# A change to a kernel

A Trainium2 kernel in raw Bass. Each change is traced through the code before it is run; then its result is given, and at the end why.

## The inputs

From the reference program:

~~~python
D_MODEL = 1024
BATCH = 1
SEQ = 1024
DEPTH = 1
CHUNK = 64
N_MEM = 256
RMS_EPS = 1e-6
ATT_HEADS = 16
ATT_KV_HEADS = 2
ATT_HEAD_DIM = 64
ATT_GROUP = ATT_HEADS // ATT_KV_HEADS
ATT_DIM = ATT_HEADS * ATT_HEAD_DIM
KV_DIM = ATT_KV_HEADS * ATT_HEAD_DIM
ATT_WINDOW = 128
WIN_CHUNKS = ATT_WINDOW // CHUNK
BAND = WIN_CHUNKS * CHUNK
NEG_INF = -1e30
RWKV_HEAD = 64
RWKV_HEADS = D_MODEL // RWKV_HEAD
RWKV_DIM = RWKV_HEADS * RWKV_HEAD
LORA_W = 64
LORA_A = 64
LORA_G = 128
RWKV_SHIFT_SIZES = (RWKV_DIM, RWKV_DIM, RWKV_DIM, LORA_W, LORA_A, LORA_G)
RWKV_SHIFT_DIM = 3 * RWKV_DIM + LORA_W + LORA_A + LORA_G
GN_EPS = 64e-5
IN_SIZES = (ATT_DIM, KV_DIM, KV_DIM, RWKV_SHIFT_DIM, D_MODEL, D_MODEL)
D_IN = ATT_DIM + 2 * KV_DIM + RWKV_SHIFT_DIM + 2 * D_MODEL
X_HEADS = 4
X_HEAD_DIM = D_MODEL // X_HEADS
D_FF = 2816
kernel_name = 'hybrid_swa_sinks_rwkv7_macaron_block'
~~~

The reference program's inputs, by name, type and shape:

~~~text
x: float32 [1, 1024, 1024]
mem: float32 [1, 256, 1024]
ffn1_norm: float32 [1, 1024]
ffn1_w_gate: float32 [1, 1024, 2816]
ffn1_w_up: float32 [1, 1024, 2816]
ffn1_w_down: float32 [1, 2816, 1024]
mix_norm: float32 [1, 1024]
w_in: float32 [1, 1024, 6656]
attn_sinks: float32 [1, 16]
rwkv_mu: float32 [1, 3328]
rwkv_w0: float32 [1, 1024]
rwkv_w2: float32 [1, 64, 1024]
rwkv_a0: float32 [1, 1024]
rwkv_a2: float32 [1, 64, 1024]
rwkv_g2: float32 [1, 128, 1024]
rwkv_k_k: float32 [1, 1024]
rwkv_k_a: float32 [1, 1024]
rwkv_r_k: float32 [1, 16, 64]
rwkv_ln_w: float32 [1, 1024]
rwkv_ln_b: float32 [1, 1024]
w_out: float32 [1, 1024, 1024]
cross_norm: float32 [1, 1024]
mem_norm: float32 [1, 1024]
w_cq: float32 [1, 1024, 1024]
w_ckv: float32 [1, 1024, 2048]
w_co: float32 [1, 1024, 1024]
ffn2_norm: float32 [1, 1024]
ffn2_w_gate: float32 [1, 1024, 2816]
ffn2_w_up: float32 [1, 1024, 2816]
ffn2_w_down: float32 [1, 2816, 1024]
final_norm: float32 [1024]
~~~

## The kernel

This version passes the check below. Parts that the changes do not touch are left out, as marked.

~~~python
import concourse.bass as bass
from concourse import mybir
from contextlib import ExitStack
import numpy as np
F32 = mybir.dt.float32
F32R = mybir.dt.float32r
ACT = mybir.ActivationFunctionType
ALU = mybir.AluOpType
AX = mybir.AxisListType
ds = bass.ds
P = 128
SBUF_WORDS = 53200
D = 1024
KT = D // P
T = 1024
HALF = 512
NF = 2816 // P
CH = 64
KEEP_WORDS = 2 * (CH + T) + (T // CH) * P + 2 * T
# ... lines 20 to 49 left out
    where, at = {}, 0
# ... lines 51 to 54 left out
def build(nc, d, out, x_spill, m_spill, h_spill, a_spill, mem_spill):
    table, where = constants()
    ctx = ExitStack()
    with ctx:
        def sem(name):
            return ctx.enter_context(nc.semaphore(name))
        BASE = table.shape[1] + NPAR * KT + 2 + 16 + 2 * 16 + 8 + KT * T + KEEP_WORDS
        arena = ctx.enter_context(nc.sbuf_tensor("arena", [P, BASE], F32))
        opened = []
        work = [None]
        bank = ctx.enter_context(nc.psum_tensor("bank", [P, 8, 512], F32))
        half_parts = [ctx.enter_context(nc.sbuf_tensor(f"half_{part}", [P, KT, HALF], F32R)) for part in PARTS]
        half_panels = [ctx.enter_context(nc.sbuf_tensor(f"panels_{part}", [P, 2, KT, P], F32R)) for part in PARTS]
        FREE = SBUF_WORDS - BASE - 2 * KT * HALF - 2 * 2 * KT * P
        class Region:
            def __init__(self, at):
                self.at = at
            def __call__(self, *dims):
# ... lines 73 to 78 left out
                assert self.at <= BASE + FREE, self.at
# ... lines 80 to 92 left out
        xT = keep(KT, T)
# ... lines 94 to 96 left out
        def open_work(scope):
            work[0] = scope.enter_context(nc.sbuf_tensor(f"work{len(opened)}", [P, FREE], F32))
# ... lines 99 to 106 left out
        class Norm:
# ... lines 108 to 112 left out
            def __init__(self, src, scratch, name, width, dst=None, parts=None, bk=6, acc=None, rows=None,
# ... lines 114 to 117 left out
                self.sq = sq if rows is not None or spots is not None else [scratch(width), scratch(width)]
                self.acc = scratch(width) if acc is None else acc
# ... lines 120 to 122 left out
                Norm.splits += parts is not None
                Norm.square_sums += rows is None
# ... lines 125 to 127 left out
            def value(self, kt):
                return self.sq[kt % len(self.sq)] if self.dst is None else self.dst[:, kt]
            def square(self, act, kt):
                if self.spots is not None:
# ... lines 132 to 137 left out
            def add_square(self, dve, j):
# ... lines 139 to 141 left out
                if self.spots is not None:
# ... lines 143 to 170 left out
            def pool_low(self, pool, tiles=range(0, KT, 2)):
                if self.parts:
                    for kt in tiles:
                        self.subtract_low(pool, nc.gpsimd, kt)
            def subtract_low(self, eng, ops, kt):
                eng.wait_ge(self.high, KT * self.s0 + kt + 1)
                for (high, at, n), (low, _, _) in zip(self.pieces(0), self.pieces(1)):
                    last = ops.tensor_tensor(low[:, kt], self.value(kt)[:, at:at + n], high[:, kt].bitcast(F32),
                                             ALU.subtract)
                last.then_inc(self.low[kt % 2], 1)
# ... lines 181 to 200 left out
            def dve_average(self, dve):
                nb = self.blocks
                if self.rows is None:
# ... lines 204 to 223 left out
            def dve_scale(self, dve, tiles=range(KT)):
                for kt in tiles:
                    if self.parts and kt >= 2 and self.dst is None:
                        self.wait(dve, kt - 2)
                    self.scale_tile(dve, kt)
                    if self.parts and kt > 0 and (kt % 2 == 0 or self.dst is not None):
                        self.subtract_low(dve, nc.vector, kt - 1)
                if self.parts and tiles[-1] == KT - 1:
                    self.subtract_low(dve, nc.vector, KT - 1)
# ... lines 233 to 258 left out
        x_view = x_spill.rearrange("p (k t) -> p k t", t=T)
        s_kept_x = [sem(f"x_kept{n}") for n in range(2)]
        def ffn(done, w_gate, w_up, w_down, norm_name, nrm=None):
            scope = ExitStack()
            RING, STEPS, DOWN_RING, ACT_RING, LATE = 3, 2 * NF, 8, 10, 6
            PRE = 2 * done
            def sem(name):
                ffn_used[done].append(ffn_sems[done].enter_context(nc.semaphore(f"{name}{done}")))
                return ffn_used[done][-1]
            def two_parts(name, *dims):
                return [scope.enter_context(nc.sbuf_tensor(f"{name}_{part}{done}", [P, *dims], F32R))
                        for part in ("high", "low")]
            work[0] = scope.enter_context(nc.sbuf_tensor(f"ffn_work{done}", [P, 4 * HALF], F32))
            region = Region(BASE)
            raw = [Region(RAW0)(KT, 2, 2 * P), Region(xT_at)(KT, 2, 2 * P)]
            s_one = Region(S_ONE)(KT // 2, 2, P)
            post = [region(HALF) for _ in range(3)]
# ... lines 276 to 282 left out
            panel = [raw[0].rearrange("p a b c -> p (a b c)")[:, i * T:(i + 1) * T] for i in range(4)]
# ... lines 284 to 299 left out
            if front:
                flat_tiles = [work[0][:, i * D:(i + 1) * D] for i in range(2)] + [s_one.rearrange("p a b c -> p (a b c)")]
                tiles = [t.rearrange("p (a b) -> p a b", b=P) for t in flat_tiles]
                tiles += [raw[0][:, :, e, P:2 * P] for e in range(2)]
# ... lines 304 to 327 left out
            def block_of(g, name):
                if g < 2:
                    return raw_block(raw[0], MOVED[name] if g else name)
                return raw_block(raw[(g + 1) % 2], name)
# ... lines 332 to 413 left out
            with nc.Block() as block:
                @block.sync
                def _(sp):
                    def load_group(g):
                        for e, src in enumerate((wg, wu)):
                            sp.dma_start(raw[(g + 1) % 2][:, :, e], src[:, :, g * 2 * P:(g + 1) * 2 * P]).then_inc(
                                s_raw[(g + 1) % 2], 16)
                    def load_block(name, sem_loaded):
                        kh, fh = int(name[2]) - 1, int(name[1]) - 1
                        at, to = 2 * P + fh * P, raw_part(raw[0], MOVED[name])
# ... lines 424 to 439 left out
                    def load_rows():
# ... lines 441 to 445 left out
                        def first_weights(i):
                            kts, fh = ((slice(0, 4), 0), (slice(4, KT), 0), (slice(0, KT), 1))[i]
                            for e, src in enumerate((wg, wu)):
                                sp.dma_start(raw[0][:, kts, e, fh * P:(fh + 1) * P],
# ... lines 450 to 530 left out
                def _(pool):
                    def subtract_low(q, src):
                        pool.wait_ge(s_high, lowered(q))
                        high, low = slot(0, q), slot(1, q)
                        nc.gpsimd.tensor_tensor(low, src, high.bitcast(F32), ALU.subtract).then_inc(s_low, 1)
# ... lines 536 to 546 left out
                    for q in range(1 if front else PRE, NQ0):
                        subtract_low(q, block_of(0, FIRST_PANELS[q]))
                        if front and q == 3:
                            nrm[1].pool_root(pool)
                    for g in range(1, GROUPS):
                        for k, name in enumerate(ORDER):
                            subtract_low(panel_index(g, k), weight_of(g, name))
# ... lines 554 to 562 left out
                def _(pe):
                    mm = nc.tensor.matmul
                    def turn_tile(t):
                        pe.wait_ge(s_tile[t % 5], 16 * (t // 5 + 1))
                        for j in range(2):
                            b = TILE_BANKS[t][j]
                            before = {3: 0, 4: 1, 5: 4, 6: 2, 7: 5}.get(t)
                            if before is not None:
# ... lines 571 to 703 left out
                def _(act):
# ... lines 705 to 856 left out
                def _(dve):
# ... lines 858 to 1027 left out
            scope.close()
            return nxt
        ffn_sems, ffn_used = [ExitStack(), ExitStack()], [[], []]
        w_in = panels(d["w_in"])
        mix_norm = ffn(0, d["w_gate1"], d["w_up1"], d["w_down1"], "ffn1_norm")
        class Space:
            def __init__(self, t, at=0):
                self.t, self.at = t, at
            def __call__(self, *dims):
                n = int(np.prod(dims))
                assert self.at + n <= self.t.shape[1], (self.at, n, self.t.shape)
                v = self.t[:, self.at:self.at + n]
                self.at += n
                if len(dims) == 2:
                    v = v.rearrange("p (a b) -> p a b", a=dims[0])
                elif len(dims) == 3:
                    v = v.rearrange("p (a b c) -> p a b c", a=dims[0], b=dims[1])
                return v
        THREE = ((0, 0), (0, 1), (1, 0))
        kept = Space(arena[:, area_at:BASE])
        hA, pw = half_parts, half_panels
        kd = kept(2, CH + T)
        v_win = kept(T // CH, P)
        uT = kept(T)
        ugT = kept(T)
        kT, v_all, vT_mem = (kept.t[:, at:at + 2 * D].rearrange("p (a b) -> p a b", b=b)
                             for at, b in ((0, NMEM), (2 * (CH + T), D), (2 * (CH + T) + 2 * D, NMEM)))
        w_out, wkv = panels(d["w_out"]), panels(d["w_ckv"])
        shared_sems, shared_used = ExitStack(), []
        def shared():
            own = ExitStack()
            def sem(name):
                shared_used.append(shared_sems.enter_context(nc.semaphore(name)))
                return shared_used[-1]
            hB = [own.enter_context(nc.sbuf_tensor(f"mix_h2_{part}", [P, KT, HALF], F32R)) for part in PARTS]
            third = [own.enter_context(nc.sbuf_tensor(f"third_panel_{part}", [P, KT, P], F32R)) for part in PARTS]
            mem_parts = [own.enter_context(nc.sbuf_tensor(f"mem_{part}", [P, KT, NMEM], F32R)) for part in PARTS]
            space = Space(own.enter_context(nc.sbuf_tensor(
                "shared_work", [P, FREE - 2 * KT * HALF - 2 * KT * NMEM - 2 * KT * P], F32)))
# ... lines 1067 to 1069 left out
            nrm.sq = [space(HALF) for _ in range(2)]
            panel = [space(KT, P) for _ in range(3)]
            vT = space(CH + T)
            raw = space(2, T + 1)
            diff = space(T)
            mem_rows, mem_sq = [space(D) for _ in range(MT)], diff
            mem_sum, mem_mean, mem_root = space(MT), space(MT), space(MT)
            s_pan = [sem(f"shared_panel_loaded{j}") for j in range(3)]
# ... lines 1078 to 1098 left out
            with nc.Block() as block:
                @block.sync
                def _(sp):
                    def load(i):
                        if i >= 3:
                            sp.wait_ge(s_plow, i - 2)
                        name = ROUNDED[i]
                        if name in ("ak0", "ak1"):
                            at = COLS["ak"] + int(name[2]) * CH
                            for e in range(2):
                                sp.dma_start(panel[i % 3][:, :, e * CH:(e + 1) * CH],
                                             w_in[:, :, at:at + CH]).then_inc(s_pan[i % 3], 16)
                            return
                        at = COLS[name]
                        sp.dma_start(panel[i % 3][:], w_in[:, :, at:at + P]).then_inc(s_pan[i % 3], 16)
                    load(0)
                    for t in range(MT):
                        sp.dma_start(mem_rows[t], d["mem"][t * P:(t + 1) * P, :]).then_inc(s_mem, 16)
                    load(1)
                    load(2)
# ... lines 1119 to 1121 left out
                    load(3)
# ... lines 1123 to 1127 left out
                    load(4)
# ... lines 1129 to 1134 left out
                def _(pool):
# ... lines 1136 to 1141 left out
                    nc.gpsimd.memset(raw[:, :, 0:1], 0.0).then_inc(s_pad, 1)
# ... lines 1143 to 1150 left out
                def _(pe):
# ... lines 1152 to 1198 left out
                def _(act):
                    def round_panel(i):
                        act.wait_ge(s_pan[i % 3], LOADED[i])
# ... lines 1202 to 1213 left out
                    dst = [raw[:, 0, 1:], raw[:, 1, 1:], vT[:, CH:], kd[:, 0, CH:], kd[:, 1, CH:]]
# ... lines 1215 to 1242 left out
                def _(dve):
                    def gate_inputs():
                        dve.wait_ge(s_pad, 3)
                        for j, dst in enumerate([uT, ugT]):
                            dve.wait_ge(s_stored, 1 + j)
                            nc.vector.tensor_sub(diff[:], raw[:, j, 0:T], raw[:, j, 1:T + 1]).then_inc(s_mix, 1)
                            dve.wait_ge(s_mix, 2 * j + 1)
                            nc.vector.scalar_tensor_tensor(out=dst[:], in0=diff[:], scalar=par_u[:, j:j + 1],
                                                           in1=raw[:, j, 1:T + 1], op0=ALU.mult,
# ... lines 1252 to 1265 left out
                        nc.vector.scalar_tensor_tensor(out=mem_parts[1][:, kt], in0=mem_bank(kt),
                                                       scalar=gain("mem_norm", kt),
                                                       in1=mem_parts[0][:, kt].bitcast(F32), op0=ALU.mult,
                                                       op1=ALU.subtract).then_inc(s_mlow, 1)
                    for g in range(4):
                        dve.wait_ge(s_vt, g + 1)
                        nc.vector.tensor_copy(v_win[:, 4 * g:4 * g + 4, :].rearrange("p a b -> p (a b)"),
                                              bank[:, V_BANK[g], :]).then_inc(s_vw, 1)
                    dve.wait_ge(s_vw, 4)
            own.close()
# ... lines 1276 to 1285 stand in the diff
            UNITS = ITER * NP
            KV, OUT = UNITS, UNITS + 2 * KT
            ALL = OUT + 2
            mem_in = [hA[w][:, 0:KT // 2].rearrange("p a b -> p (a b)").rearrange("p (a b) -> p a b", b=NMEM)
                      for w in range(2)]
            def points(i):
                if i < ITER - 1:
                    return [NP * (i + 1) + j for j in range(NP - 1)]
                if i == ITER - 1:
                    return [None] + [KV + j for j in range(NP - 2)]
                if i == ITER:
                    return [KV + NP - 1 + j for j in range(NP - 1)]
                return [OUT - 2, OUT - 1]
            def inside(i):
                if i < ITER - 1:
                    return [NP * (i + 2) - 1]
                return [KV + NP - 2] if i == ITER - 1 else list(range(OUT - 6, OUT - 2))
            def stored(i, odd):
                return max(u for u in points(i) if u is not None and u % 2 == odd) + 1
            PIECES = (2, 3, 0, 1)
            DIFFS_FIRST = (ITER - 1,)
            raw = [a(KT, P) for _ in range(2)]
            prob, prob_t = a(NC, P), a(NC, P)
            base, before = ([a(NC, P) for _ in range(2)] for _ in range(2))
            assert a.at == KT * T
            scaled = a2(NC, 2, CH)
# ... lines 1312 to 1320 stand in the diff
            b_tok, k_tok, v_tok = ([a2(NC, CH) for _ in range(2)] for _ in range(3))
            state = a2(PAIRS, 2, CH)
            p1, sa = a2(CH), a2(CH)
            y_sb, yc, ysq = a2(HALF), a2(HALF), a2(HALF)
            mrg = [a2(HALF) for _ in range(2)]
            keep_row, alibi = a2(HALF), a2(P)
            mx, es, den = a2(NC), a2(NC), a2(NC)
            root_in, root, minus_half = a2(4, 2), a2(4, 2), a2(4, 2)
            half = a2(3, PAIRS)
            spread = a2(4, 2, CH)
# ... lines 1331 to 1337 left out
            x_st, z_st = by_chunk(flat(prob_t)[:, 0:HALF]), by_chunk(work[:, HALF:T])
            pend = [a2(NC) for _ in range(2)]
            n_st, n_raw = [by_chunk(work[:, 0:HALF]), by_chunk(flat(prob_t)[:, HALF:T])], by_chunk(t2)
            pex, pinv = ld, cum
            sems = {}
            def S(name):
                if name not in sems:
                    sems[name] = mix_sems.enter_context(nc.semaphore(name))
                return sems[name]
# ... lines 1347 to 1376 left out
            with nc.Block() as block:
                @block.sync
                def _(sp):
                    def load(unit):
                        if unit >= ALL:
                            return
                        if unit >= 4:
                            sp.wait_ge(S("panel_low"), unit - 3)
                        if unit < KV:
                            src = w_in[:, :, col(unit):col(unit) + P]
                        elif unit < OUT:
                            src = wkv[:, :, (unit - KV) * P:(unit - KV + 1) * P]
                        else:
                            src = w_out[:, :, (unit - OUT) * P:(unit - OUT + 1) * P]
                        sp.dma_start(raw[unit % 2][:], src).then_inc(s_raw[unit % 2], 16)
                    def load_piece(q):
                        if q < 2:
                            sp.wait_ge(S("xt_added"), 2 * len(LEVELS) * ITER)
                        else:
                            sp.wait_ge(S("piece_low"), q - 1)
                        for j in range(2):
                            sp.wait_ge(s_mw[j], 16 * (PAIRS // 2))
                        k = 2 * PIECES[q]
# ... lines 1400 to 1405 stand in the diff
                            sp.wait_ge(S("lora_ready"), 2 * i)
                        sp.dma_start(lora[0:CH, 0, :], d["w2"][:, at:at + P]).then_inc(s_lora, 16)
                        sp.dma_start(lora[CH:P, 0, :], d["a2"][:, at:at + P]).then_inc(s_lora, 16)
                        sp.dma_start(lora[:, 1, :], d["g2"][:, at:at + P]).then_inc(s_lora, 16)
                    def write_merged(b):
                        sp.wait_ge(S("merged_ready"), b + 1)
                        at = b % PAIRS * T + b // PAIRS * HALF
                        sp.dma_start(m_spill[:, at:at + HALF], mrg[b % 2][:]).then_inc(s_mw[b % 2], 16)
                    def load_second_half():
                        sp.wait_ge(S("proj_ready"), NP * PAIRS)
# ... lines 1416 to 1422 left out
                            sp.dma_start(mem_in[w].rearrange("p a b -> p (a b)").bitcast(F32), mem_spill[w]).then_inc(
                                s_memin, 16)
                    load(2)
                    load(3)
                    load_lora(0)
                    for used in shared_used:
                        sp.sem_clear(used)
                    for unit in range(4, NP + 2):
                        load(unit)
                    for i in range(ITER + 2):
# ... lines 1433 to 1438 stand in the diff
                            load_piece(3)
                        if i + 1 < ITER:
                            load_lora(i + 1)
                        for j in range(3, NP + 2):
                            load(NP * (i + 1) + j)
                        if i == PAIRS - 2:
                            load_second_half()
                        if i == ITER - 2:
                            load_mem()
                        if i > 1:
                            write_merged(i - 2)
                @block.gpsimd
                def _(pool):
                    G = nc.gpsimd
                    def subtract_panel(unit):
                        pool.wait_ge(S("panel_high"), unit - 1)
                        pool.wait_ge(S("panel_low"), unit - 2)
# ... lines 1456 to 1462 stand in the diff
                        if live:
                            pool.wait_ge(S("proj_stored"), NP * i + 3)
                            if i < PAIRS:
                                G.tensor_copy(zsave[:, :, p:p + 1], zraw[:, :, HALF:HALF + 1]).then_inc(
                                    S("edge_copied"), 1)
                            else:
                                G.tensor_copy(zraw[:, :, 0:1], zsave[:, :, p:p + 1]).then_inc(S("edge_copied"), 1)
                            pool.wait_ge(S("edge_copied"), i + 1)
                            if i > 0:
                                pool.wait_ge(S("rk_ready"), i)
                                pool.wait_ge(S("bonus_used"), i)
                                pool.wait_ge(S("v_tok_ready"), i)
                            for j in range(3):
                                G.tensor_tensor(mixed[j][:], zraw[:, j, 0:HALF], zraw[:, j, 1:1 + HALF],
# ... lines 1477 to 1527 left out
                    for i in range(ITER + 2):
# ... lines 1529 to 1531 left out
                        if i == ITER - 1:
                            subtract_panel(KV + 5)
# ... lines 1534 to 1537 left out
                def _(pe):
# ... lines 1539 to 1543 left out
                    def project(unit, first=0, end=TERMS):
# ... lines 1545 to 1548 left out
                        for term in range(first, end):
# ... lines 1550 to 1552 left out
                            if unit == KV and term == 0:
                                pe.wait_ge(s_memin, 32)
                            dst, src = bank[:, unit % 2, :], hA[hp][:, kt]
                            if unit >= KV:
# ... lines 1557 to 1574 left out
                    def prepare(i):
# ... lines 1576 to 1578 left out
                        units = points(i)
                        def point(j):
                            if j < len(units) and units[j] is not None:
# ... lines 1582 to 1586 left out
                        if live:
                            pe.wait_ge(S("proj_stored"), NP * i + 4)
                            for n in range(NC):
                                at = (window + n) * CH
                                last = heads(two(F2)[:, n, :], q_t[:, n * CH:(n + 1) * CH], kd[:, g, at:at + P])
                            last.then_inc(S("att_scores_ready"), 1)
# ... lines 1593 to 1644 left out
                        if live:
                            seen("prob_t_stored")
                            seen("rk_ready")
# ... lines 1648 to 1656 left out
                    def solve(i):
# ... lines 1658 to 1683 left out
                        def score_slot(s):
                            every = range(NC)
                            if s == 0:
                                seen("rows_ready", 4, 4)
                                seen("oa_ready")
# ... lines 1689 to 1708 left out
                            elif s == 6:
                                seen("n_stored")
                                seen("n_copied")
                                by_heads(F0, lambda n: vm[:, n * CH:(n + 1) * CH], lambda n: c("stack_ident"),
# ... lines 1713 to 1819 left out
                def _(act):
                    A = nc.scalar.activation
                    def round_panel(unit):
                        act.wait_ge(s_raw[unit % 2], 16 * (unit // 2))
                        act.wait_ge(S("proj_ready"), unit - 1)
                        A(pw[0][:, unit % 2], raw[unit % 2], ACT.Copy).then_inc(S("panel_high"), 1)
# ... lines 1826 to 1830 left out
                    def store(unit):
# ... lines 1832 to 1834 left out
                        if unit >= KV:
                            m = unit - KV
                            ins = A(kT[:, m] if m < KT else vT_mem[:, m - KT], src[:, 0:NMEM], ACT.Copy)
                        elif j < 3:
                            if i > 0:
                                act.wait_ge(S("mixed"), 3 * i)
                            ins = A(zraw[:, j, 1:1 + HALF], src, ACT.Copy)
                        elif j == 3:
                            if i > 0:
                                act.wait_ge(S("att_scores_ready"), i)
                            ins = A(q_t[:], src, ACT.Copy)
                        else:
                            if i > 0:
                                act.wait_ge(S("oa_ready") if j == 4 else S("g_gated"), i)
                            ins = A((ga_t, gb_t)[j - 4][:], src, ACT.Tanh, scale=0.5)
                        ins.then_inc(S("proj_stored"), 1)
                    def prepare(i):
# ... lines 1852 to 1857 left out
                        def next_unit(j):
                            if j < len(points(i)) and points(i)[j] is not None:
                                store(points(i)[j])
                                round_panel(points(i)[j] + 2)
# ... lines 1862 to 1864 left out
                        if live:
# ... lines 1866 to 1872 left out
                            seen("mixed", 3, 1)
                            A(t1[:], km[:], ACT.Square, scale=par_of("k_k", p)).then_inc(S("kk_squared"), 1)
                            A(kk[:], km[:], ACT.Copy, scale=par_of("k_k", p)).then_inc(S("kk_unscaled"), 1)
# ... lines 1876 to 1959 left out
                def _(dve):
# ... lines 1961 to 1968 left out
                    def prepare(i):
# ... lines 1970 to 1976 left out
                        def mix(j, mu):
                            seen("diff_ready", 3, j + 1)
                            V.scalar_tensor_tensor(out=mixed[j][:], in0=mixed[j][:], scalar=par_of(mu, p),
                                                   in1=zraw[:, j, 1:1 + HALF], op0=ALU.mult,
                                                   op1=ALU.add).then_inc(S("mixed"), 1)
# ... lines 1982 to 1993 left out
                        if live:
                            made = mark(V.tensor_scalar(alibi[:], c("dist"), c("neg_slope")[:, p:p + 1], None, ALU.mult))
                            seen("att_scores_ready")
# ... lines 1997 to 2028 left out
                            seen("mixed", 3, 3)
                            kp_made = mark(V.scalar_tensor_tensor(out=kp[:], in0=t2[:], scalar=1.0, in1=km[:],
# ... lines 2031 to 2033 left out
                            else:
                                lower_panel(KV + 2)
# ... lines 2036 to 2038 left out
                            V.tensor_tensor(k_ch, by_chunk(kp), by_chunk(pinv), ALU.mult).then_inc(
                                S("rows_ready"), 1)
                            if i < ITER - 1:
                                spread_kk()
                            V.tensor_tensor(cur[:, :, 1, :], by_chunk(rm), by_chunk(pin), ALU.mult).then_inc(
                                S("rows_ready"), 1)
                            V.scalar_tensor_tensor(out=t1[:], in0=rm[:], scalar=par_of("r_k", p), in1=kp[:],
                                                   op0=ALU.mult, op1=ALU.mult).then_inc(S("rk_ready"), 1)
# ... lines 2047 to 2050 left out
                            kk_made = mark(V.tensor_tensor(kk[:], bank[:, F1, :], kk[:], ALU.mult))
                            after(kk_made)
                            made = mark(V.scalar_tensor_tensor(out=t2[:], in0=av[:], scalar=1.0, in1=kk[:],
                                                               op0=ALU.add, op1=ALU.mult))
                            seen("exclusive_ready")
                            V.scalar_tensor_tensor(out=cur[:, :, 0, :], in0=by_chunk(kk), scalar=-1.0,
                                                   in1=by_chunk(pex), op0=ALU.mult, op1=ALU.mult).then_inc(
                                                       S("rows_ready"), 1)
                            after(made)
                            V.scalar_tensor_tensor(out=b_ch, in0=by_chunk(t2), scalar=0.5, in1=by_chunk(pinv),
# ... lines 2061 to 2074 stand in the diff
                        if out:
                            pb = b2 % PAIRS
                            seen_out("var_scale_ready")
                            seen_out("yc_stored")
                            made = mark(V.tensor_tensor(yc[:], bank[:, Y, :], yc[:], ALU.mult))
                            after(made)
                            seen_out("bonus_ready_ln")
                            made = mark(V.scalar_tensor_tensor(out=yc[:], in0=yc[:], scalar=par_of("ln_w", pb),
                                                               in1=bonus[b2 % 2][:], op0=ALU.mult, op1=ALU.add))
                            after(made)
# ... lines 2085 to 2089 left out
                        if live:
                            seen("att_out_ready")
                            if out:
                                seen_out("merged_ready")
                            V.scalar_tensor_tensor(out=oa[i % 2][:], in0=ga_t[:], scalar=1.0, in1=bank[:, F0, :],
                                                   op0=ALU.add, op1=ALU.mult).then_inc(S("oa_ready"), 1)
                            dve.wait_ge(S("proj_stored"), NP * i + 6)
                            seen("g_stored")
                            V.scalar_tensor_tensor(out=g_out[i % 2][:], in0=gb_t[:], scalar=1.0, in1=g_raw[:],
                                                   op0=ALU.add, op1=ALU.mult).then_inc(S("g_gated"), 1)
# ... lines 2100 to 2105 stand in the diff
                        dve.wait_ge(S("panel_high"), unit - 1)
                        dve.wait_ge(S("panel_low"), unit - 2)
                        V.tensor_tensor(pw[1][:, unit % 2], raw[unit % 2], pw[0][:, unit % 2].bitcast(F32),
                                        ALU.subtract).then_inc(S("panel_low"), 1)
                    def lower_piece(q):
                        dve.wait_ge(S("piece_high"), q + 1)
                        dve.wait_ge(S("piece_low"), q)
                        k = 2 * PIECES[q]
                        V.tensor_tensor(hA[1][:, k:k + 2], staged[q % 2], hA[0][:, k:k + 2].bitcast(F32),
                                        ALU.subtract).then_inc(S("piece_low"), 1)
# ... lines 2116 to 2176 left out
                    V.tensor_copy(by_chunk(keep_row), over_chunks(c("keep"))).then_inc(s_zero, 1)
                    dve.wait_ge(s_zero, 4)
                    dve.wait_ge(S("halves_ready"), 3)
                    for i in range(ITER + 2):
                        prepare(i)
                        if i <= ITER:
                            solve(i)
                    dve.wait_ge(S("piece_low"), 4)
            own.close()
            return list(sems.values()), s_mw
# ... lines 2187 to 2199 stand in the diff
            assert r.at <= BASE + own_words
            qh = vT_mem.rearrange("p a b -> p (a b)").rearrange("p (a b) -> p a b", b=T)
            nx = [Norm(xT[:, :, n * HALF:(n + 1) * HALF], rn, "cross_norm", HALF, parts=[[src[0][n]], [src[1][n]]], bk=7)
                  for n in range(2)]
# ... lines 2204 to 2210 stand in the diff
            Q, CO, HEADS_READY = 2 * KT, 2 * KT + 2 * XH, 2 * KT + 2 * XH
            def flat(t):
                return t.rearrange("p a b -> p (a b)")
            def half(t, kt, n):
                return t[:, kt, n * HALF:(n + 1) * HALF]
            def panel_view(k):
                if k < Q:
                    return w_out[:, :, k % KT * P:(k % KT + 1) * P]
                if k < CO:
                    return wq[:, :, (k - Q) * P:(k - Q + 1) * P]
                o = k - CO if k < CO + KT else k - CO - KT + 2
                return w_co[:, :, o * P:(o + 1) * P]
            def load(sp, k):
                if k >= 4:
                    sp.wait_ge(s_wlow, k - 3)
                sp.dma_start(raw[k % 2][:], panel_view(k)).then_inc(s_pan[k % 2], 16)
            def round_high(act, slot, k, pair):
                act.wait_ge(s_pan[slot], pair * 16)
                act.wait_ge(s_ready, k - 1)
                nc.scalar.activation(pw[0][:, slot], raw[slot][:], ACT.Copy).then_inc(s_whigh, 1)
            def subtract_low(eng, slot, k, ops=nc.gpsimd):
                eng.wait_ge(s_whigh, k - 1)
                ops.tensor_tensor(pw[1][:, slot], raw[slot][:], pw[0][:, slot].bitcast(F32),
                                        ALU.subtract).then_inc(s_wlow, 1)
# ... lines 2235 to 2249 left out
            UNITS = [(0, 0), (0, 1), (1, 0), (1, 1)] + [(o, n) for n in range(2) for o in range(2, KT)]
# ... lines 2251 to 2262 left out
                dve.wait_ge(s_ready, k)
                nc.vector.tensor_tensor(half(xT, o, n), bank[:, bk, :], half(xT, o, n), ALU.add).then_inc(s_padd, 1)
            with nc.Block() as block:
                @block.sync
                def _(sp):
                    x_view = x_spill.rearrange("p (k t) -> p k t", t=T)
                    m_view = m_spill.rearrange("p (k t) -> p k t", t=T)
                    def load_x(n, j):
                        sp.dma_start(xT[:, 4 * j:4 * j + 4, n * HALF:(n + 1) * HALF],
                                     x_view[:, 4 * j:4 * j + 4, n * HALF:(n + 1) * HALF]).then_inc(s_x[2 * n + j], 16)
# ... lines 2273 to 2281 stand in the diff
                    load_merged(0)
                    for used in mixer_sems:
                        sp.sem_clear(used)
                    load(sp, 4)
                    load_merged(1)
                    load(sp, 5)
                    load_x(1, 0)
                    load(sp, 6)
                    load_x(1, 1)
                    for k in range(7, Q + 2):
                        load(sp, k)
                    with sp.Fori(1, XH) as i:
                        for t in range(2):
                            sp.wait_ge(s_wlow, i * 2 + (Q + t - 3))
                            sp.dma_start(raw[t][:], wq[:, :, t * P:][:, :, ds(i * NMEM, P)]).then_inc(s_pan[t], 16)
                    for k in range(CO, CO + 4):
                        load(sp, k)
# ... lines 2299 to 2301 left out
                    for k in range(CO + 4, CO + KT + 4):
                        load(sp, k)
# ... lines 2304 to 2310 left out
                    for k in range(CO + KT + 4, FFN_PANEL):
                        load(sp, k)
# ... lines 2313 to 2315 left out
                def _(pe):
# ... lines 2317 to 2451 left out
                def _(pool):
# ... lines 2453 to 2455 left out
                    for k in range(2, Q + 2):
                        if k == KT + 2:
                            nx[0].pool_root(pool)
                        if 4 <= k < KT + 2:
                            for _ in range(2 if k < 6 else 1):
# ... lines 2461 to 2466 left out
                    with pool.Fori(1, XH + 1) as i:
                        for t in range(2):
                            subtract_low(pool, t, i * 2 + (Q + t))
# ... lines 2470 to 2474 left out
                def _(act):
# ... lines 2476 to 2507 left out
                    for k in range(2, Q + 2):
# ... lines 2509 to 2511 left out
                        if 4 <= k < KT + 2:
                            for _ in range(2 if k < 6 else 1):
# ... lines 2514 to 2554 left out
                def _(dve):
# ... lines 2556 to 2568 left out
                        link(V.tensor_reduce(den[:], prob[:], AX.X, ALU.add))
                        link(V.reciprocal(den[:], den[:]))
                        V.tensor_tensor(prob[:], prob[:], den[:].unsqueeze(2).broadcast_to([P, 8, NMEM]),
                                        ALU.mult).then_inc(s_norm, 1)
                    def store_out(i, first_bank):
                        for t in range(2):
                            dve.wait_ge(s_o, i * 2 + (t + 1))
                            b = first_bank + 2 * t
                            V.tensor_scalar(flat(oT[:, ds(i * 2 + t, 1), :]), flat(bank[:, b:b + 2, :]),
                                            1.0, None, ALU.mult).then_inc(s_os, 1)
# ... lines 2579 to 2588 stand in the diff
                            nx[0].add_square(dve, KT - 1)
                        elif k == KT:
                            nx[0].dve_spread(dve)
                        elif KT + 1 <= k < KT + 5:
                            nx[0].dve_scale(dve, range(2 * (k - KT - 1), 2 * (k - KT)))
                    nx[1].add_square(dve, KT - 1)
                    nx[1].dve_spread(dve)
                    nx[1].dve_scale(dve)
                    with dve.Fori(0, LAST) as i:
                        softmax(i)
# ... lines 2599 to 2601 left out
                    for u in range(CLOSE):
# ... lines 2603 to 2606 left out
                        if k < FFN_PANEL:
                            subtract_low(dve, k % 2, k, V)
# ... lines 2609 to 2620 left out
                                nf[1].add_square(dve, i)
                        if KT < u <= KT + 4:
                            dve.wait_ge(s_kept_x[0], 32)
                            nf[0].dve_scale(dve, range(2 * (u - KT - 1), 2 * (u - KT)))
                        if u > KT:
                            nf[1].add_square(dve, u - KT + 2)
                    dve.wait_ge(s_padd, Q + 2 * KT)
                    nf[0].wait(dve, KT - 2)
                    nf[0].wait(dve, KT - 1)
            scope.close()
# ... lines 2631 to 2636 stand in the diff
def kernel(**inputs):
    import concourse.bacc as _bacc
    from concourse.bass_utils import run_bass_kernel_spmd as _run
    def col(v):
        return np.ascontiguousarray(np.reshape(v, (-1, P)).T)
    g = {k: np.asarray(v) for k, v in inputs.items()}
    mu = g["rwkv_mu"][0]
    vec = {"ffn1_norm": g["ffn1_norm"][0], "mix_norm": g["mix_norm"][0], "cross_norm": g["cross_norm"][0],
           "mem_norm": g["mem_norm"][0], "ffn2_norm": g["ffn2_norm"][0], "final_norm": g["final_norm"],
           "mu_r": mu[0:D], "mu_k": mu[D:2 * D], "mu_v": mu[2 * D:3 * D], "w0": g["rwkv_w0"][0],
# ... lines 2647 to 2649 left out
    arrays = {
# ... lines 2651 to 2654 left out
        "w_in": g["w_in"][0], "w2": g["rwkv_w2"][0], "a2": g["rwkv_a2"][0], "g2": g["rwkv_g2"][0],
        "w_out": g["w_out"][0], "w_cq": g["w_cq"][0], "w_ckv": g["w_ckv"][0], "w_co": g["w_co"][0],
# ... lines 2657 to 2662 left out
    out = nc.dram_tensor("out", (T, D), F32, kind="ExternalOutput").ap()
    x_spill = nc.dram_tensor("x_spill", (P, KT * T), F32, kind="Internal").ap()
    m_spill = nc.dram_tensor("m_spill", (P, KT * T), F32, kind="Internal").ap()
# ... lines 2666 to 2670 left out
    return r.results[0]["out"].reshape(1, T, D)
~~~

## The check

Each version is built for the chip and then run in the instruction-level simulator with its race detector on. The run must end, and the outputs must be finite and agree with the reference within bounds. A version can fail by a data race, a semaphore race, a deadlock, NaN or inf, wrong values, a read of memory that it has not written, or a refusal by the build. The simulator fills memory that was never written with NaN and refuses most reads of bytes that still belong to an earlier tile. The race detector takes semaphore waits and drains, with what follows from them, as order. Queue order serves between TensorE's matmuls and transposes, except in the row-tile case below; on another engine it does not order a compute instruction's write after an earlier compute instruction's read, whatever the distance. It also counts as data races, when nothing orders them, two engines on one PSUM bank and 32-partition quadrant, reads included; two matmuls from different row tiles of one tiling mode into one bank and quadrant; and two Pool instructions in which different Q7 cores both read or both write the same 16 partitions, the cores being counted from each operand's start partition. A wait on an engine's compute instruction covers its earlier compute instructions. Most reads of SBUF or PSUM bytes last written under another tensor's name are refused, padding included.

## Change 1, to the kernel above

~~~diff
--- before.py
+++ after.py
@@ -1276,10 +1276,14 @@
         shared()
         ffn_sems[0].close()
         mix_sems = ExitStack()
+        bridge_scope = ExitStack()
+        bridge = bridge_scope.enter_context(nc.sbuf_tensor("bridge", [P, 2, KT, P], F32))
+        s_cross_panel = [sem(f"cross_panel_loaded{j}") for j in range(2)]
         def mixer():
             own = ExitStack()
             a = Space(xT.rearrange("p a b -> p (a b)"))
-            a2 = Space(own.enter_context(nc.sbuf_tensor("mix_work", [P, FREE], F32)))
+            a2 = Space(own.enter_context(nc.sbuf_tensor("mix_work", [P, FREE - 2 * KT * P], F32)))
+            a3 = Space(bridge.rearrange("p a b c -> p (a b c)"))
             ITER = 2 * PAIRS
             PROJ = ["k", "r", "v", "q", "ga", "gb"]
             NP = len(PROJ)
@@ -1312,9 +1316,9 @@
             g_out, oa, bonus = ([a2(HALF) for _ in range(2)] for _ in range(3))
             ar = [a2(NC, 3, CH) for _ in range(2)]
             zraw, zsave = a2(3, HALF + 1), a2(3, PAIRS)
-            q_t, ga_t, gb_t = a2(HALF), a2(HALF), a2(HALF)
+            q_t, ga_t, gb_t, kp = a3(HALF), a3(HALF), a3(HALF), a3(HALF)
             lora = a2(2, P)
-            km, rm, vm, kp = a2(HALF), a2(HALF), a2(HALF), a2(HALF)
+            km, rm, vm = a2(HALF), a2(HALF), a2(HALF)
             mixed = [km, rm, vm]
             ld, cum, pin = a2(HALF), a2(HALF), a2(HALF)
             kk, av, t1, t2, g_raw = a2(HALF), a2(HALF), a2(HALF), a2(HALF), a2(HALF)
@@ -1400,6 +1404,9 @@
                         sp.dma_start(staged[q % 2],
                                      m_spill.rearrange("p (k t) -> p k t", t=T)[:, k:k + 2, 0:HALF]).then_inc(
                                          s_piece[q % 2], 16)
+                    def load_out(o):
+                        sp.dma_start(bridge[:, o - 2],
+                                     w_out[:, :, o * P:(o + 1) * P]).then_inc(s_cross_panel[o % 2], 16)
                     def load_lora(i):
                         at = i % PAIRS * P
                         if i > 0:
@@ -1433,6 +1440,13 @@
                         if i == ITER:
                             load_piece(0)
                             load_piece(1)
+                            sp.wait_ge(S("att_scores_ready"), ITER)
+                            sp.wait_ge(S("oa_ready"), ITER)
+                            sp.wait_ge(S("g_gated"), ITER)
+                            sp.wait_ge(S("rk_ready"), ITER)
+                            sp.wait_ge(S("rows_ready"), 4 * ITER)
+                            load_out(2)
+                            load_out(3)
                         load(NP * (i + 1) + 2)
                         if i > ITER:
                             load_piece(2)
@@ -1456,7 +1470,7 @@
                         G.tensor_tensor(pw[1][:, unit % 2], raw[unit % 2], pw[0][:, unit % 2].bitcast(F32),
                                         ALU.subtract).then_inc(S("panel_low"), 1)
                     def next_panel(i, j):
-                        if i != ITER - 1 and j < len(points(i)) and points(i)[j] is not None:
+                        if i not in (ITER - 1, ITER) and j < len(points(i)) and points(i)[j] is not None:
                             subtract_panel(points(i)[j] + 2)
                     def prepare(i):
                         p, live, out = i % PAIRS, i < ITER, i > 1
@@ -2061,14 +2075,21 @@
                                                    op0=ALU.mult, op1=ALU.mult).then_inc(S("rows_ready"), 1)
                         if i == ITER - 1:
                             lower_panel(KV + 3)
+                        if i == ITER:
+                            lower_panel(KV + 7)
+                            lower_panel(KV + 8)
                         if out:
                             if not live:
                                 store_var()
+                            if i == ITER:
+                                lower_panel(KV + 9)
                             seen_out("var_rooted")
                             V.tensor_copy(spread, root[:].unsqueeze(3).broadcast_to([P, 4, 2, CH])).then_inc(
                                 S("var_spread"), 1)
                         if i == ITER - 1:
                             lower_panel(KV + 4)
+                        if i == ITER:
+                            lower_panel(KV + 10)
                         if i > ITER:
                             lower_piece(2)
                             lower_panel(OUT + 1)
@@ -2100,6 +2121,8 @@
                             seen("bonus_ready")
                             V.tensor_tensor(bonus[i % 2][:], bank[:, F2, :], vm[:], ALU.mult).then_inc(
                                 S("bonus_used"), 1)
+                        if i == ITER:
+                            lower_panel(KV + 11)
                         if i > ITER:
                             lower_piece(3)
                     def lower_panel(unit):
@@ -2187,13 +2210,13 @@
         mixer_sems, s_mw = mixer()
         def cross():
             scope = ExitStack()
-            own_words = FREE - 2 * KT * HALF
+            own_words = FREE - 2 * KT * HALF - 2 * KT * P
             work[0] = scope.enter_context(nc.sbuf_tensor("cross_work", [P, own_words], F32))
             hB = [scope.enter_context(nc.sbuf_tensor(f"cross_h2_{part}", [P, KT, HALF], F32R)) for part in PARTS]
             src = [[hA[w], hB[w]] for w in range(2)]
             r = Region(BASE)
             oT = r(KT, T)
-            raw = [r(KT, P) for _ in range(2)]
+            raw = [bridge[:, j] for j in range(2)]
             vh, mx, den = r(MT, NMEM), r(8), r(8)
             rn = Region(r.at)
             prob, prob_t = r(8, NMEM), r(MT, T)
@@ -2204,7 +2227,7 @@
             s_vtr, s_vst = sem("mem_v_transposed"), sem("mem_v_stored")
             s_merged = [sem(f"merged_reloaded{j}") for j in range(2)]
             s_x = [sem(f"x_reloaded{j}") for j in range(4)]
-            s_pan = [sem(f"cross_panel_loaded{j}") for j in range(2)]
+            s_pan = s_cross_panel
             s_whigh, s_wlow, s_ready = sem("cross_panel_high"), sem("cross_panel_low"), sem("panel_products_ready")
             s_shigh, s_slow, s_padd = sem("source_high"), sem("source_low"), sem("project_added")
             w_co, wq = panels(d["w_co"]), panels(d["w_cq"])
@@ -2273,9 +2296,7 @@
                     def load_merged(j):
                         sp.dma_start(oT[:, 4 * j:4 * j + 4, HALF:T],
                                      m_view[:, 4 * j:4 * j + 4, HALF:T]).then_inc(s_merged[j], 16)
-                    load(sp, 2)
                     load_x(0, 0)
-                    load(sp, 3)
                     load_x(0, 1)
                     for j in range(2):
                         sp.wait_ge(s_mw[j], 16 * PAIRS)
@@ -2579,10 +2600,13 @@
                     dve.sem_inc(s_os, 2)
                     for k in range(Q):
                         n, o = divmod(k, KT)
+                        if k == 0:
+                            subtract_low(dve, k % 2, k + 2, V)
                         if o % 4 == 0:
                             dve.wait_ge(s_x[2 * n + o // 4], 16)
                         add_out(dve, n, o, k % 4, k + 1)
-                        subtract_low(dve, k % 2, k + 2, V)
+                        if k > 0:
+                            subtract_low(dve, k % 2, k + 2, V)
                         if 2 <= o:
                             nx[n].add_square(dve, o - 1)
                         if k == KT - 1:
@@ -2631,6 +2655,7 @@
             return nf
         shared_sems.close()
         nf = cross()
+        bridge_scope.close()
         mix_sems.close()
         ffn(1, d["w_gate2"], d["w_up2"], d["w_down2"], "ffn2_norm", nf)
         ffn_sems[1].close()
~~~

### Trace

1. The hunks, in order.
- Hunk 1 adds `bridge` [P,2,KT,P] F32 and two semaphores `s_cross_panel`. It shrinks `mix_work` by 2·KT·P and adds the space `a3`.
- Hunk 2 moves `q_t, ga_t, gb_t, kp` to `a3`.
- Hunk 3 adds `load_out(o)`: DMA of `w_out` columns into `bridge[:, o-2]`, incrementing `s_cross_panel[o % 2]`.
- Hunk 4 adds five waits and `load_out(2)`, `load_out(3)` to sync at i == ITER.
- Hunk 5 makes Pool's `next_panel` skip i == ITER.
- Hunks 6 and 7 add DVE `lower_panel` for KV+7 to KV+11 at i == ITER.
- Hunks 8 and 9 shrink `cross_work`, place cross `raw` in `bridge`, and take `s_pan` from `s_cross_panel`.
- Hunk 10 drops `load(sp, 2)` and `load(sp, 3)`.
- Hunk 11 puts the k = 0 `subtract_low` before `add_out`.
- Hunk 12 closes `bridge_scope`.

2. Space. `bridge` has 2·8·128 = 2048 words per partition. `mix_work` loses 2048 and gives up four buffers of 512, which is 2048. `a3` fills exactly 2048, so its assert `self.at + n <= self.t.shape[1]` holds. In cross, `own_words` loses 2048 and `r` no longer hands out two 1024-word panels. The total is unchanged in both phases.

3. Scopes. `bridge` opens before `mix_work`, outlives it, and closes after cross's `scope.close()`, so nesting is proper. In cross, `bridge` takes the first 2048 words and `oT` shifts up by 2048. `vh` and what follows keep their old physical places, as does `hB`. Both `bridge[:, j]` and the old `r(KT, P)` are [P, KT, P] views.

4. Names. Is anything in `bridge` read before it is written under that name? ACT's `store` writes `q_t`, `ga_t` and `gb_t` before `proj_stored` releases their readers, and DVE writes `kp` before its `after` waits. The panels reach cross through `bridge` too, so the name is the same across the two blocks.

5. Which mixer tiles does each DMA overwrite? `bridge[:, 0]` is words 0 to 1023, `q_t` and `ga_t`. `bridge[:, 1]` is words 1024 to 2047, `gb_t` and `kp`. The last `q_t` read is PE's score group at i = 15, ending in `att_scores_ready` = 16 = ITER. `ga_t` is last read by the op that increments `oa_ready`, and `gb_t` by the one for `g_gated`. The printed `kp` readers are the `k_ch` product and the `t1` op with `rk_ready`. All of these are waited for at ITER counts, and `rows_ready` at 4·16 = 64 is DVE's fourth row op of i = 15, later than both `kp` reads. A wait on an engine's compute instruction covers its earlier compute instructions, the write of `kp` included. Readers in left-out lines cannot be judged.

6. Can sync's new waits hang? They need only DVE's and PE's `prepare(15)`. The last, `g_gated` = 16, needs `proj_stored` = 96, which is unit 95. Sync loads units KV+2 to KV+7 (98 to 103) in trip i = 15, before it reaches these waits. Already in trip 16, `load_piece(0)` waits for `xt_added` at its full ITER count. The new waits therefore add no dependence on anything sync has yet to load.

7. Panel coverage. `points(16)` is KV+5 to KV+9, so `next_panel` had named KV+7 to KV+11. DVE now lowers KV+7, 8, 9, 10 and 11, once each. `inside(16)` is KV+10 to KV+13, whose successors KV+12 to KV+15 are not named by the changed condition. `lower_panel(u)` waits for `panel_low` u−2, so the chain hands over by exact count from Pool to DVE and back. The slot in `pw[1]` is free because `panel_high` u−1 follows ACT's wait for `proj_ready` u−1.

8. Does DVE block itself in `prepare(16)`? `lower_panel(KV+8)` needs sync to load KV+8, which comes after `load_piece(0)`. Would `xt_added` need DVE's `solve(16)`? PE must project KV+8, in `points(16)`, inside its own `prepare(16)`, before PE's `solve(16)`; in the passing version the same load stood behind the same wait. So that count cannot depend on PE's `solve(16)`, and this cycle is absent.

9. Interleaving with the variance chain. KV+7 and KV+8 are j = 0 and 1, lowered before `store_var`. KV+9 is j = 2, before `var_spread`; KV+10 is j = 3, after it; KV+11 is j = 4, at the end. At ITER−1 DVE lowers KV+3 (j = 2) before `var_spread` and KV+4 (j = 3) after it. If the PE and ACT point positions are the same for non-live trips, the order fits. PE's and ACT's exact points are left out, so a hang here stays possible but has no printed support.

10. Semaphores across blocks. Each `s_cross_panel` gets one 16 in the mixer. The Trainium skill's DMA page says a transfer has landed only at the full 16, and that two in flight should not share a semaphore; here each has its own. They are not in `mixer_sems` or `shared_used`, so no printed clear touches them. They are created while `shared_sems` is still open, so they cannot share its numbers. Cross's first `round_high` has k = 2, slot 0, pair 1, and waits for 16. `load(sp, 4)` waits for `s_wlow` 1, that is, panel 2 rounded and lowered, before it writes `bridge[:, 0]` again and brings the semaphore to 32.

11. Reordered DVE at k = 0. `subtract_low(dve, 0, 2, V)` waits for `s_whigh` 1. ACT's rounding of panel 2 waits for `s_pan[0]` 16 and `s_ready` 1, the first product. `add_out` also waits for `s_ready` 1. The subtraction thus needs nothing from the addition, unless ACT's left-out lines put a wait for `s_padd` before the first rounding. For k = 1 and later the order is as before. `V` already serves the old call.

12. Engine legality. The new DVE ops are SBUF to SBUF on 128 partitions. `lower_panel` has two SBUF inputs, both starting at partition 0, so the quadrant hazard on the Trainium skill's VectorE page does not arise. The new DMAs copy F32 to F32 from the sync queue.

13. Weighing. No printed line gives a race or a wrong slot. The riskiest access is the DMA into `bridge[:, 1]` over `kp` while the mixer still runs; it is closed by `sp.wait_ge(S("rows_ready"), 4 * ITER)` together with `rk_ready` and `g_gated`. The remaining doubt is a cycle through left-out PE or ACT points in `prepare(16)`, or a hidden reader of `kp` or `q_t`. The forecast is a pass.

Verdict before the run: it passes the check (chance of passing: 77 in 100).

### Result

The version passed the check.

## Why change 1 passed

A near version read memory that it had not written, or went out of bounds:

~~~text
RuntimeError: Attempt to read data for sbuf tensor cross_work (id: 24) accessed memory that's potentially conflicting with
  - mix_work (line 1283, 
~~~

From that version to this one (the hunks that bear on the fault; 2 others are left out):

~~~diff
--- before.py
+++ after.py
@@ -1277,9 +1277,12 @@
         ffn_sems[0].close()
         mix_sems = ExitStack()
+        bridge_scope = ExitStack()
+        bridge = bridge_scope.enter_context(nc.sbuf_tensor("bridge", [P, 2, KT, P], F32))
         s_cross_panel = [sem(f"cross_panel_loaded{j}") for j in range(2)]
         def mixer():
             own = ExitStack()
             a = Space(xT.rearrange("p a b -> p (a b)"))
-            a2 = Space(own.enter_context(nc.sbuf_tensor("mix_work", [P, FREE], F32)))
+            a2 = Space(own.enter_context(nc.sbuf_tensor("mix_work", [P, FREE - 2 * KT * P], F32)))
+            a3 = Space(bridge.rearrange("p a b c -> p (a b c)"))
             ITER = 2 * PAIRS
             PROJ = ["k", "r", "v", "q", "ga", "gb"]
@@ -1314,7 +1317,7 @@
             ar = [a2(NC, 3, CH) for _ in range(2)]
             zraw, zsave = a2(3, HALF + 1), a2(3, PAIRS)
-            q_t, ga_t, gb_t = a2(HALF), a2(HALF), a2(HALF)
+            q_t, ga_t, gb_t, kp = a3(HALF), a3(HALF), a3(HALF), a3(HALF)
             lora = a2(2, P)
-            km, rm, vm, kp = a2(HALF), a2(HALF), a2(HALF), a2(HALF)
+            km, rm, vm = a2(HALF), a2(HALF), a2(HALF)
             mixed = [km, rm, vm]
             ld, cum, pin = a2(HALF), a2(HALF), a2(HALF)
@@ -1403,6 +1406,5 @@
                                          s_piece[q % 2], 16)
                     def load_out(o):
-                        at = KT * T + (o - 2) * KT * P
-                        sp.dma_start(a2.t[:, at:at + KT * P].rearrange("p (a b) -> p a b", a=KT),
+                        sp.dma_start(bridge[:, o - 2],
                                      w_out[:, :, o * P:(o + 1) * P]).then_inc(s_cross_panel[o % 2], 16)
                     def load_lora(i):
@@ -1442,5 +1444,6 @@
                             sp.wait_ge(S("oa_ready"), ITER)
                             sp.wait_ge(S("g_gated"), ITER)
-                            sp.wait_ge(S("mixed"), 3 * ITER)
+                            sp.wait_ge(S("rk_ready"), ITER)
+                            sp.wait_ge(S("rows_ready"), 4 * ITER)
                             load_out(2)
                             load_out(3)
@@ -2214,5 +2217,5 @@
             r = Region(BASE)
             oT = r(KT, T)
-            raw = [r(KT, P) for _ in range(2)]
+            raw = [bridge[:, j] for j in range(2)]
             vh, mx, den = r(MT, NMEM), r(8), r(8)
             rn = Region(r.at)
~~~

The riskiest point is carrying two panels from the mixer's block into cross. `load_out` runs in the mixer, and cross rounds those bytes with no load of its own, since `load(sp, 2)` and `load(sp, 3)` are gone.

The near version wrote them through `a2.t`, so under the name `mix_work`. Cross then read them through `r(KT, P)`, under the name `cross_work`. Its message names exactly these two tensors; the reading instruction is not named, likely the first rounding of `raw[0]`. The deciding rule is the check's own: most reads of SBUF or PSUM bytes last written under another tensor's name are refused.

Here `sp.dma_start(bridge[:, o - 2],` writes and `raw = [bridge[:, j] for j in range(2)]` reads one tensor, opened outside both `mix_work` and `cross_work`.

The second risk is reuse of the bytes while the mixer still runs, since `q_t, ga_t, gb_t, kp` fill all 2048 words. The waits on `att_scores_ready`, `oa_ready`, `g_gated` and `rk_ready` at 16 and `rows_ready` at 64 follow every printed reader. Arrival is covered by `s_cross_panel`: 16 on each before rounding.

The trace in hindsight. The forecast was right. Step 4 decided it: writer and reader share the name `bridge`; step 5 closed the overwrite. Step 6 is false where it says the new waits "need only DVE's and PE's `prepare(15)`": `g_gated` also needs `proj_stored` 96, which ACT increments in `store`, and unit 95 is in `inside(14)`. Step 8 asks about DVE's `solve(16)` but argues only about PE's; the lines that increment `xt_added` are left out. Step 9 rested on left-out PE and ACT points, step 11 on left-out ACT lines. The pass settles for the checker that no cycle arises there and that no hidden reader of `kp` or `q_t` races with the DMAs. A chip run is not run.

To carry over. When a load is moved ahead of a phase change, check that the bytes are written and read under one tensor that outlives both phases, and that the early DMA waits for the last reader of every tile it overlays.
